# A change to a kernel

A Trainium2 kernel in Tile. Each change is traced through the code before it is run; then its result is given, and at the end why.

## The inputs

From the reference program:

~~~python
D_MODEL = 1024
BATCH = 1
SEQ = 1024
DEPTH = 1
N_HEADS = 8
HEAD_DIM = 64
ATTN_WIDTH = N_HEADS * HEAD_DIM
N_IDX_HEADS = 8
IDX_DIM = 64
TOPK_MAX = 256
Q_BLOCK = 128
CONV_CH = 512
CONV_KERNEL = 31
D_FF = -(-8 * D_MODEL // (3 * 256)) * 256
PLE_DIM = 256
EPS = 1e-6
IN_SIZES = (ATTN_WIDTH, ATTN_WIDTH, ATTN_WIDTH, N_IDX_HEADS * IDX_DIM, IDX_DIM,
            N_IDX_HEADS, 2 * CONV_CH, D_MODEL, D_MODEL)
IN_WIDTH = sum(IN_SIZES)
kernel_name = "hybrid_dsa_conformer_gated_block"
_first_inputs = setup_inputs
_narrow_inputs = setup_inputs
~~~

The reference program's inputs, by name, type and shape:

~~~text
x: float32 [1, 1024, 1024]
p: float32 [1, 1, 1024, 256]
g_mix: float32 [1, 1024]
w_in: float32 [1, 1024, 5192]
g_q: float32 [1, 64]
g_k: float32 [1, 64]
conv_w: float32 [1, 31, 1, 512]
conv_b: float32 [1, 512]
conv_ln_g: float32 [1, 512]
conv_ln_b: float32 [1, 512]
w_attn_o: float32 [1, 512, 1024]
w_conv_o: float32 [1, 512, 1024]
w_out: float32 [1, 1024, 1024]
g_ffn: float32 [1, 1024]
w_ffn_gate: float32 [1, 1024, 2816]
w_ffn_up: float32 [1, 1024, 2816]
w_ffn_down: float32 [1, 2816, 1024]
g_ple: float32 [1, 1024]
w_ple_gate: float32 [1, 1024, 1024]
w_ple_proj: float32 [1, 256, 1024]
~~~

## The kernel

This version passes the check below.

~~~python
from contextlib import ExitStack
import numpy as np
import concourse.bacc as bacc
import concourse.bass as bass
import concourse.tile as tile
from concourse import mybir
from concourse._compat import with_exitstack
from concourse.bass_utils import run_bass_kernel_spmd
from concourse.masks import make_identity
F32 = mybir.dt.float32
FR = mybir.dt.float32r
BF16 = mybir.dt.bfloat16
F16 = mybir.dt.float16
I32 = mybir.dt.int32
AF = mybir.ActivationFunctionType
ALU = mybir.AluOpType
PSUM = bass.MemoryType.PSUM
DRAM = bass.MemoryType.DRAM
P = 128
S = 1024
D = 1024
H = 512
NH = 8
HD = 64
CC = 512
TAPS = 31
TOPK = 256
EPS = 1e-6
BIG = 3.0e38
NEG = -1.0e30
MASKED = 1.5e38
PSCALE = 4096.0
UNITS = 39
WBUFS = 3
RAWS = 2
SQ_N = (2, 2, 2, 2, 0, 0, 0, 0)
IX1 = (0, 0, 1, 1, 1, 1, 1, 1)
IXT = (0, 2, 2, 2, 2, 2, 3, 3)
MIX = 'iic' * 12
T_C, C_C = (2, 2, 2), (4, 4, 4)
T_G, G_C = 2, (4,) * 16
T_K, K_C = 3, (4, 4, 4, 4)
V_C, V_NORM = (5, 5, 50, 50), (0, 0, 0, 1)
FILL = (2, 2, 2, 2, 2, 1, 1, 1)
FIRST = (0, 1)
PAIRS = tuple(range(2, 22, 2))
CHUNKS = ((0, 1, 2, 3), (4, 5, 6, 7), (8, 9, 10, 11), (12, 13, 14, 15), (20, 21), (16, 17, 18, 19))
DOWN = [0, 4, 8, 12, 16, 18]
V_MIX, V_FFN, V_PLE = 0, 8, 16
V_GQ, V_GK = 24, 25
V_CB, V_LG, V_LB = 26, 30, 34
V_CW = 38
V_N = 38 + 4 * TAPS
@with_exitstack
def tile_layer(ctx: ExitStack, tc: tile.TileContext, A, out):
    nc = tc.nc
    pe, dve, act, pool, sp = nc.tensor, nc.vector, nc.scalar, nc.gpsimd, nc.sync
    cp = ctx.enter_context(tc.tile_pool(name="const", bufs=1))
    up = ctx.enter_context(tc.tile_pool(name="units", bufs=UNITS))
    gp = ctx.enter_context(tc.tile_pool(name="psg", bufs=2, space=PSUM))
    mp = ctx.enter_context(tc.tile_pool(name="psm", bufs=3, space=PSUM))
    fp = ctx.enter_context(tc.tile_pool(name="psf", bufs=1, space=PSUM))
    dp = ctx.enter_context(tc.tile_pool(name="spill", bufs=1, space=DRAM))
    cnt = [0]
    def nm(s):
        cnt[0] += 1
        return f"{s}_{cnt[0]}"
    def U(name="u", dt=F32, shape=(P, S)):
        return up.tile(list(shape), dt, tag="u", name=nm(name))
    def UW(tag, dt=FR):
        return up.tile([P, S], dt, tag=tag, name=nm(tag), bufs=RAWS if tag == "raw" else WBUFS)
    def C(shape, dt=F32, name="c"):
        n = nm(name)
        return cp.tile(list(shape), dt, tag=n, name=n)
    def PG():
        return gp.tile([P, S], F32, tag="g", name=nm("g"))
    def PM(shape=(P, 512)):
        return mp.tile(list(shape), F32, tag="m", name=nm("m"))
    vecs = C((P, V_N), name="vecs")
    ident = C((P, P), name="ident")
    make_identity(nc, ident)
    ones = C((P, 1), name="ones")
    pool.memset(ones, 1.0)
    mhalf = C((P, 16), name="mhalf")
    pool.memset(mhalf, -0.5)
    headsel = C((P, 2), name="headsel")
    pool.memset(headsel, 0.0)
    for u in range(2):
        pool.memset(headsel[64 * u:64 * u + 64, u:u + 1], 1.0)
    def pump(gen, k=1):
        for _ in range(k):
            next(gen, None)
    def chain(*gens):
        for g in gens:
            yield from g
    def mv(dst, src):
        sp.dma_start(dst.bitcast(F32), src.bitcast(F32))
    def vec(c):
        return vecs[:, c:c + 1]
    def load_w(src):
        n = src.shape[-1]
        raw = UW("raw", F32)[:, :n]
        sp.dma_start(raw, src)
        return raw
    def split_w(raw, lo_eng, keep):
        n = raw.shape[-1]
        hi, lo = (U("wk", FR), U("wk", FR)) if keep else (UW("whi")[:, :n], UW("wlo")[:, :n])
        act.activation(hi, raw, AF.Copy)
        lo_eng.tensor_tensor(lo, raw, hi.bitcast(F32), op=ALU.subtract)
        return hi, lo
    HV = [slice(0, 512), slice(512, 1024)]
    plan, loaded, made = [], [], []
    def want(name, i=None, eng=None, keep=False):
        plan.append((name, i, eng or dve, keep))
    def load(n):
        while len(loaded) < min(n, len(plan)):
            n_, i_ = plan[len(loaded)][:2]
            loaded.append(load_w(A[n_] if i_ is None else A[n_][i_]))
    def stage(n):
        while len(made) < min(n, len(plan)):
            load(len(made) + 1)
            made.append(split_w(loaded[len(made)], *plan[len(made)][2:]))
    def weights(name, i=None, ahead=2):
        at_ = weights.at
        assert plan[at_][:2] == (name, i), (plan[at_], name, i)
        stage(at_ + ahead)
        load(at_ + ahead + 1)
        weights.at += 1
        t = made[at_]
        made[at_] = None
        return t
    weights.at = 0
    def split_x(hi, lo, x, lo_eng=None):
        act.activation(hi, x, AF.Copy)
        (lo_eng or dve).tensor_tensor(lo, x, hi.bitcast(F32), op=ALU.subtract)
    def gemm(groups, W, X, k0=0, k1=None, fill=None, per=()):
        K = len(W)
        for k in range(k0, K if k1 is None else k1):
            if fill is not None:
                pump(fill, per[k])
            for t, (wi, xi) in enumerate(((0, 0), (0, 1), (1, 0))):
                for ps, sl in groups:
                    pe.matmul(ps, lhsT=W[k][wi], rhs=X[k][xi][:, sl],
                              start=(k == 0 and t == 0), stop=(k == K - 1 and t == 2))
    def halves(ps):
        return [(ps[:, 0:512], slice(0, 512)), (ps[:, 512:1024], slice(512, 1024))]
    def wk(wt, K, off=0, width=P, stride=P):
        return [(wt[0][:, off + k * stride: off + k * stride + width],
                 wt[1][:, off + k * stride: off + k * stride + width]) for k in range(K)]
    def rstd_of(sumsq_ps, scale, width):
        ms = up.tile([P, 16], F32, tag="s64", name=nm("ms"), bufs=4)[:, :width]
        dve.tensor_scalar(ms, sumsq_ps, scale, EPS, op0=ALU.mult, op1=ALU.add)
        r = up.tile([P, 16], F32, tag="s64", name=nm("r"), bufs=4)[:, :width]
        pool.tensor_tensor(r, ms, mhalf[:, :width], op=ALU.pow)
        return r
    def colsum(x, tbs):
        ps = PM()
        for i, tb in enumerate(tbs):
            pe.matmul(ps[:, i:i + 1], lhsT=x[:, tb * P:(tb + 1) * P], rhs=ones,
                      start=True, stop=True)
        return ps[:, :len(tbs)]
    def replicate(r, n):
        reps = []
        for h in range(0, n, 4):
            ps = PM()
            for i in range(4):
                pe.transpose(ps[:, i * P:(i + 1) * P], r[:, h + i:h + i + 1].to_broadcast([P, P]), ident)
            reps.append(ps)
        return reps
    def accum_sq(ss, x, sl):
        sq = U("sq")
        act.activation(sq[:, sl], x[:, sl], AF.Square)
        if ss[0] is None:
            ss[0] = sq
        else:
            dve.tensor_tensor(ss[0][:, sl], ss[0][:, sl], sq[:, sl], op=ALU.add)
    def rms_stats(acc, hs):
        tbs = list(range(hs[0] * 4, hs[-1] * 4 + 4))
        return rstd_of(colsum(acc, tbs), 1.0 / D, len(tbs))
    def rms_apply(xs, gcol, hs, HI, LO, r):
        sl = slice(hs[0] * 512, hs[-1] * 512 + 512)
        rep = replicate(r, 4 * len(hs))
        h, prev = None, None
        for k in range(len(xs) + 1):
            if k < len(xs):
                h = U("h")
                for r_, hf in zip(rep, hs):
                    s_ = HV[hf]
                    dve.scalar_tensor_tensor(h[:, s_], xs[k][:, s_], vec(gcol + k), r_, op0=ALU.mult, op1=ALU.mult)
            if prev is not None:
                split_x(HI[k - 1][:, sl], LO[k - 1][:, sl], prev[:, sl], pool if k % 2 else dve)
            prev = h
            yield
    for i in range(2):
        want("w_pp", i)
    want("w_kiwi")
    for i in range(4):
        want("w_qi", i)
    for i in range(4):
        want("w_ca", i)
        want("w_cg", i)
    for n in range(8):
        want("w_ga", n)
        want("w_gc", n)
    for name in ("w_k", "w_v", "w_q", "w_co", "w_ao"):
        for i in range(4):
            want(name, i, pool if name in ("w_co", "w_ao") else dve)
    for i in range(16):
        want("w_out", i % 8, dve)
    for f in FIRST:
        want("w_fg", f, dve, True)
        want("w_fu", f, dve, True)
    xs = []
    spill_pw = []
    hhi = [U("hhi", FR) for _ in range(8)]
    hlo = [U("hlo", FR) for _ in range(8)]
    hT = list(zip(hhi, hlo))
    gqk = C((P, 1), name="gqk")
    wi = C((P, 8, 8), name="wi")
    ppw = []
    def x_loads(n):
        for _ in range(n):
            t = U("x")
            sp.dma_start(t, A["xT"][len(xs)])
            xs.append(t)
    def pw_block(n, pT, then):
        ps = PG()
        wt = wk(ppw[n // 4], 2, off=(n % 4) * 256)
        if n:
            gemm(halves(ps), wt, pT)
        else:
            for h in halves(ps):
                gemm([h], wt, pT)
        then()
        o = U("pw")
        if n in (1, 3):
            dve.tensor_copy(o, ps)
        else:
            act.activation(o, ps, AF.Copy)
        d = dp.tile([P, S], F32, tag=f"pw{n}", name=nm("pw"))
        sp.dma_start(d, o)
        spill_pw.append(d)
    def start():
        pin = [[U("p")[:, 0:512] for _ in range(2)] for _ in HV]
        ws = [slice(0, 256), slice(256, 1024)]
        raws = [U("pw"), UW("raw", F32)]
        for i in range(2):
            sp.dma_start(pin[i][0], A["pT"][0][:, HV[i]])
            sp.dma_start(raws[i][:, ws[i]], A["w_pp"][0][:, ws[i]])
            sp.dma_start(pin[i][1], A["pT"][1][:, HV[i]])
        loaded.append(None)
        x_loads(4)
        load(2)
        x_loads(4)
        sp.dma_start(vecs, A["vecs"])
        load(3)
        whi, wlo = UW("whi"), UW("wlo")
        made.append((whi, wlo))
        pT = [(U("phi", FR), U("plo", FR)) for _ in range(2)]
        for i, sl in enumerate(HV):
            split_x(whi[:, ws[i]], wlo[:, ws[i]], raws[i][:, ws[i]])
            for k in range(2):
                split_x(pT[k][0][:, sl], pT[k][1][:, sl], pin[i][k], pool if i else dve)
        ppw.append(weights("w_pp", 0, 1))
        acc = [None]
        sqs = list(xs)
        def between(n):
            if n == 2:
                stage(2)
            for _ in range(SQ_N[n]):
                accum_sq(acc, sqs.pop(0), slice(0, S))
        for n in range(8):
            if n == 4:
                ppw.append(weights("w_pp", 1, 1))
            pw_block(n, pT, lambda: between(n))
            if n == 4:
                r0 = rms_stats(acc[0], (0, 1))
                dve.tensor_tensor(gqk, vec(V_GQ), vec(V_GK), op=ALU.mult)
            if n == 5:
                stage(3)
                load(4)
            if n == 7:
                stage(4)
                load(5)
            if n == 5:
                ap_ = rms_apply(xs, V_MIX, (0, 1), hhi, hlo, r0)
            if n >= 5:
                pump(ap_)
        return ap_
    kih = U("kih", FR)
    kil = U("kil", FR)
    wiT = U("wiT")
    def first_blocks(ap_):
        wt = weights("w_kiwi")
        ps = PG()
        gk = [(ps[0:72, HV[0]], HV[0]), (ps[0:72, HV[1]], HV[1])]
        wk_ = wk(wt, 8, width=72, stride=72)
        wq = weights("w_qi", 0, 1)
        pq = PG().rearrange("p (a b) -> p a b", a=2)
        for k in range(8):
            if k == 5:
                stage(5)
                load(6)
            pump(ap_, 1 if k < 7 else 9)
            if k < 5:
                gemm(gk, wk_, hT, k, k + 1)
                gemm(qi_groups(pq), wk(wq, 8), hT, k, k + 1)
        gemm(gk, wk_, hT, 5)
        act.activation(kih[0:64], ps[0:64], AF.Copy)
        dve.tensor_tensor(kil[0:64], ps[0:64], kih[0:64].bitcast(F32), op=ALU.subtract)
        mv(kih[64:128], kih[0:64])
        mv(kil[64:128], kil[0:64])
        dve.tensor_copy(wiT[0:8], ps[64:72])
        gemm(qi_groups(pq), wk(wq, 8), hT, 5)
        qi_out(0, pq)
    def qi_groups(ps):
        return [(ps[:, 0, 0:384], slice(256, 640)), (ps[:, 1, 0:384], slice(640, 1024))]
    def qi_out(j, ps):
        hi, lo = U("qih", FR), U("qil", FR)
        hv = hi[:, 0:768].rearrange("p (a b) -> p a b", a=2)
        lv = lo[:, 0:768].rearrange("p (a b) -> p a b", a=2)
        act.activation(hv, ps[:, :, 0:384], AF.Copy)
        dve.tensor_tensor(lv, ps[:, :, 0:384], hv.bitcast(F32), op=ALU.subtract)
        for u in range(2):
            q = qis[2 * j + u]
            rows = slice(64 * u, 64 * u + 64)
            mv(q[0:64, 0:768], hi[rows, 0:768])
            mv(q[64:128, 0:768], lo[rows, 0:768])
    keep = C((P, P), name="keep")
    pool.memset(keep, MASKED)
    pool.affine_select(out=keep, in_=keep, pattern=[[-1, P]], compare_op=ALU.is_ge,
                       fill=-MASKED, base=0, channel_multiplier=1)
    bias = {b: C((P, P * (b + 1)), BF16, name="bias") for b in range(8)}
    for b in range(2):
        pool.memset(bias[b], 0.0)
        blk = bias[b][:, P * b: P * b + P]
        pool.affine_select(out=blk, in_=blk, pattern=[[-1, P]], compare_op=ALU.is_ge,
                           fill=NEG, base=0, channel_multiplier=1)
    YB = list(range(2, 8))
    yt = {}
    for bs in ((7,), (6,), (5,), (4, 2), (3,)):
        t = U("Y")
        at_ = 0
        for b in bs:
            yt[b] = t[:, at_:at_ + P * (b + 1)]
            at_ += P * (b + 1)
    def ysl(b):
        return yt[b]
    def spans(n):
        n = max(n, 256)
        return (1, n) if n <= 512 else (2, n // 2)
    def view(ps, n):
        a, w = spans(n)
        return ps.rearrange("p (a b) -> p a b", a=2)[:, 0:a, 0:w]
    def idx_head(b, h):
        n = P * (b + 1)
        a, w = spans(n)
        for i in range(a):
            ks = slice(i * w, (i + 1) * w)
            ps = PM()[:, :w]
            for t, kk in enumerate((kih, kil)):
                pe.matmul(ps, lhsT=qis[h][:, P * b - 256: P * b - 128], rhs=kk[:, ks], start=(t == 0), stop=(t == 1))
            y = ysl(b)[:, ks]
            rel = U("rel")[:, :w]
            act.activation(rel, ps, AF.Relu, scale=HD ** -0.5)
            if h == 0:
                dve.tensor_scalar(y, rel, wi[:, b, 0:1], None, op0=ALU.mult)
            else:
                dve.scalar_tensor_tensor(y, rel, wi[:, b, h:h + 1], y, op0=ALU.mult, op1=ALU.add)
        if h == NH - 1:
            d = ysl(b)[:, P * b:]
            dve.tensor_tensor(d, d, keep, op=ALU.min)
    def idx_scores(bs, hs):
        for h in hs:
            for b in bs:
                idx_head(b, h)
                yield
    ix1 = [idx_scores((7, 6, 5), (2 * j, 2 * j + 1)) for j in range(4)]
    ix2 = idx_scores((4, 3, 2), range(NH))
    qis = [U("qis", FR) for _ in range(NH)]
    def qi_block(j):
        wt = weights("w_qi", j)
        ps = PG().rearrange("p (a b) -> p a b", a=2)
        gemm(qi_groups(ps), wk(wt, 8), hT, fill=ix1[j - 2] if j > 1 else None, per=IX1)
        if j == 1:
            pw = PM()
            for tb in range(8):
                pe.transpose(pw[:, tb * 8:tb * 8 + 8], wiT[0:8, tb * P:(tb + 1) * P], ident[0:8, 0:8])
            dve.tensor_scalar(wi.rearrange("p a b -> p (a b)"), pw[:, 0:64], float(NH) ** -0.5, None, op0=ALU.mult)
        qi_out(j, ps)
    junk = C((P, S), BF16, name="junk")
    junka = C((P, S), BF16, name="junka")
    EXPS = (126, 63, 32, 16, 8, 4, 2, 1)
    class Search:
        def __init__(self, YB, on_act):
            self.YB, self.on_act, nb = YB, on_act, len(YB)
            self.cn, self.sg, self.kk, self.lim, self.tr, self.d, self.base = (
                C((P, nb), name=n) for n in ("cn", "sg", "kk", "lim", "tr", "d", "base"))
            pool.memset(self.tr, 2.0 ** -126)
        def signs(self, i):
            b, c = self.YB[i], slice(i, i + 1)
            y, n = ysl(b), P * (b + 1)
            dve.tensor_scalar(junk[:, :n], y, 0.0, 0.0, op0=ALU.is_ge, op1=ALU.add, accum_out=self.cn[:, c])
            dve.tensor_scalar(self.d[:, c], self.cn[:, c], float(TOPK), None, op0=ALU.is_ge)
            dve.tensor_scalar(self.sg[:, c], self.d[:, c], 2.0, -1.0, op0=ALU.mult, op1=ALU.add)
            dve.tensor_scalar(y, y, self.sg[:, c], None, op0=ALU.mult)
            dve.tensor_scalar(self.kk[:, c], self.d[:, c], float(n - 2 * TOPK + 1), float(TOPK),
                              op0=ALU.mult, op1=ALU.add)
            two, less = (2.0, float(-2 - n)) if self.on_act else (1.0, -1.0)
            dve.tensor_scalar(self.lim[:, c], self.kk[:, c], two, less, op0=ALU.mult, op1=ALU.add)
        def count(self):
            for i, b in enumerate(self.YB):
                n, c = P * (b + 1), slice(i, i + 1)
                if self.on_act:
                    act.activation(junka[:, :n], ysl(b), AF.Sign, scale=-1.0, bias=self.tr[:, c],
                                   accum_out=self.cn[:, c])
                else:
                    dve.tensor_scalar(junk[:, :n], ysl(b), self.tr[:, c], 0.0, op0=ALU.is_lt, op1=ALU.add,
                                      accum_out=self.cn[:, c])
            dve.tensor_tensor(self.d, self.cn, self.lim, op=ALU.is_le)
        def step(self, i):
            self.count()
            if i == 0:
                dve.tensor_tensor(self.tr, self.tr, self.d, op=ALU.mult)
                dve.tensor_scalar(self.tr, self.tr, 2.0 ** EXPS[0], None, op0=ALU.mult)
            elif i <= 8:
                this, nxt = EXPS[i - 1], EXPS[i] if i < 8 else 0
                yes, no = 2.0 ** nxt, 2.0 ** (nxt - this)
                dve.tensor_scalar(self.d, self.d, yes - no, no, op0=ALU.mult, op1=ALU.add)
                dve.tensor_tensor(self.tr, self.tr, self.d, op=ALU.mult)
                if i == 8:
                    dve.tensor_copy(self.base, self.tr)
                    dve.tensor_scalar(self.tr, self.tr, 1.5, None, op0=ALU.mult)
            else:
                dve.scalar_tensor_tensor(self.d, self.d, -1.0 if i == 31 else -0.5, self.base, op0=ALU.add, op1=ALU.mult)
                dve.scalar_tensor_tensor(self.tr, self.d, 2.0 ** (8 - i), self.tr, op0=ALU.mult, op1=ALU.add)
        def settle(self):
            if self.on_act:
                for i, b in enumerate(self.YB):
                    n, c = P * (b + 1), slice(i, i + 1)
                    dve.tensor_scalar(junk[:, :n], ysl(b), self.tr[:, c], 0.0, op0=ALU.is_le, op1=ALU.add,
                                      accum_out=self.cn[:, c])
                dve.tensor_tensor(self.d, self.cn, self.kk, op=ALU.is_lt)
                dve.scalar_tensor_tensor(self.d, self.d, 0.75 * 2.0 ** -23, self.tr, op0=ALU.mult, op1=ALU.mult)
                dve.tensor_tensor(self.tr, self.tr, self.d, op=ALU.add)
            dve.tensor_tensor(self.tr, self.tr, self.sg, op=ALU.mult)
        def mask(self, i):
            b, c = self.YB[i], slice(i, i + 1)
            n = P * (b + 1)
            dve.tensor_scalar(ysl(b), ysl(b), self.sg[:, c], None, op0=ALU.mult)
            gteq = U("gteq", BF16, (P, 2 * S))
            gt, eq = gteq[:, :n], gteq[:, S:S + n]
            dve.tensor_scalar(gt, ysl(b), self.tr[:, c], 0.0, op0=ALU.is_gt, op1=ALU.add, accum_out=self.cn[:, c])
            dve.tensor_scalar(self.kk[:, c], self.cn[:, c], -1.0, float(TOPK), op0=ALU.mult, op1=ALU.add)
            dve.tensor_scalar(eq, ysl(b), self.tr[:, c], None, op0=ALU.is_equal)
            pre = junk.bitcast(F16)[:, :n]
            dve.tensor_tensor_scan(pre, eq, eq, 0.0, op0=ALU.add, op1=ALU.bypass)
            dve.scalar_tensor_tensor(eq, pre, self.kk[:, c], eq, op0=ALU.is_le, op1=ALU.mult)
            dve.scalar_tensor_tensor(eq, eq, -1.0, gt, op0=ALU.add, op1=ALU.add)
            dve.tensor_scalar(bias[b], eq, -NEG, None, op0=ALU.mult)
    def search(bs, on_act):
        s = Search(bs, on_act)
        for i in range(len(bs)):
            s.signs(i)
        yield
        for i in range(32):
            s.step(i)
            yield
        s.settle()
        for i in range(len(bs)):
            s.mask(i)
            yield
    glu = []
    cain = {}
    def conv_a(j, fill=None, per=()):
        wa = weights("w_ca", j)
        ps = PG()
        gemm(halves(ps), wk(wa, 8), hT, fill=fill, per=per)
        a = U("ca")
        act.activation(a, ps, AF.Copy)
        cain[j] = a
    def conv_g(j, fill=None, per=()):
        wg = weights("w_cg", j)
        ps = PG()
        gemm(halves(ps), wk(wg, 8), hT, fill=fill, per=per)
        s = U("cs")
        act.activation(s, ps, AF.Sigmoid)
        g = U("glu")
        pool.tensor_tensor(g, cain.pop(j), s, op=ALU.mult)
        glu.append(g)
    cacc = {}
    def tap(j, i):
        sh = TAPS - 1 - i
        return glu[j][:, :S - sh], slice(sh, S), vec(V_CW + j * TAPS + i)
    def conv_taps(j, taps):
        acc = U("cacc")
        cacc[j] = acc
        act.activation(acc, glu[j], AF.Identity, scale=tap(j, TAPS - 1)[2], bias=vec(V_CB + j))
        for i in taps:
            g, sl, w = tap(j, i)
            dve.scalar_tensor_tensor(acc[:, sl], g, w, acc[:, sl], op0=ALU.mult, op1=ALU.add)
            yield
    def conv_norm():
        ys = [cacc[j] for j in range(4)]
        t1, t2 = U("t1"), U("t2")
        dve.tensor_tensor(t1, ys[0], ys[1], op=ALU.add)
        dve.tensor_tensor(t2, ys[2], ys[3], op=ALU.add)
        dve.tensor_tensor(t1, t1, t2, op=ALU.add)
        yield
        cs = colsum(t1, range(8))
        mu = up.tile([P, 16], F32, tag="s64", name=nm("mu"), bufs=4)[:, :8]
        dve.tensor_scalar(mu, cs, 1.0 / CC, None, op0=ALU.mult)
        yield
        rep = replicate(mu, 8)
        acc = [None]
        for j in range(4):
            for sl, r_ in zip(HV, rep):
                dve.tensor_tensor(ys[j][:, sl], ys[j][:, sl], r_, op=ALU.subtract)
            accum_sq(acc, ys[j], slice(0, S))
        yield
        r = rstd_of(colsum(acc[0], range(8)), 1.0 / CC, 8)
        yield
        rep = replicate(r, 8)
        for j in range(4):
            for sl, r_ in zip(HV, rep):
                dve.tensor_tensor(ys[j][:, sl], ys[j][:, sl], r_, op=ALU.mult)
        for j in range(4):
            act.activation(ys[j], ys[j], AF.Silu, scale=vec(V_LG + j), bias=vec(V_LB + j))
            hi, lo = U("chi", FR), U("clo", FR)
            dve.tensor_copy(hi, ys[j])
            pool.tensor_tensor(lo, ys[j], hi.bitcast(F32), op=ALU.subtract)
            cT.append((hi, lo))
    cT = []
    VW = 2 + 3 * HD
    vall = []
    def v_block(j):
        wt = weights("w_v", j)
        ps = PG()
        gemm(halves(ps), wk(wt, 8), hT)
        vt = U("vt")
        act.activation(vt, ps, AF.Copy)
        return vt
    def v_turn(j, vt):
        pt = PG()
        for tb in range(8):
            pe.transpose(pt[:, tb * P:(tb + 1) * P], vt[:, tb * P:(tb + 1) * P], ident)
        pv = pt.rearrange("p (t h c) -> p t h c", t=8, h=2)
        r = U("vr")
        rv = r.rearrange("p (t h c) -> p t h c", t=8, h=2)
        for u in range(2):
            vv = U("vall", BF16, (P, 8, VW))
            pool.memset(vv[:, :, 0:2], 1.0)
            parts = [vv[:, :, 2 + 64 * i: 66 + 64 * i] for i in range(3)]
            act.activation(parts[0], pv[:, :, u], AF.Copy)
            dve.tensor_tensor(rv[:, :, u], pv[:, :, u], parts[0], op=ALU.subtract)
            act.activation(parts[1], rv[:, :, u], AF.Copy)
            dve.tensor_tensor(parts[2], rv[:, :, u], parts[1], op=ALU.subtract)
            vall.append(vv)
    spill_g = {}
    def gate_block(which, n):
        wt = weights("w_gc" if which else "w_ga", n)
        ps = PG()
        gemm(halves(ps), wk(wt, 8), hT)
        s = U("sg")
        act.activation(s, ps, AF.Sigmoid)
        d = dp.tile([P, S], F32, tag=f"sg{which}{n}", name=nm("sgd"))
        sp.dma_start(d, s)
        spill_g[which, n] = d
    qd, kd = [], []
    def to_dram(hi, lo, dst, name):
        ds = []
        for t, part in ((hi, "h"), (lo, "l")):
            tag = nm(name + part)
            d = dp.tile([P, S], FR, tag=tag, name=tag)
            mv(d, t)
            ds.append(d)
        dst.append(ds)
    rq, nrq = [], []
    def qk_gemm(which, j):
        wt = weights("w_k" if which else "w_q", j)
        ps = PG()
        gemm(halves(ps), wk(wt, 8), hT)
        sq = U("sq")
        act.activation(sq, ps, AF.Square)
        if which:
            o = U("k")
            act.activation(o, ps, AF.Copy, scale=gqk)
            return sq, o
        hi, lo = U("qh", FR), U("ql", FR)
        split_x(hi, lo, ps)
        to_dram(hi, lo, qd, "qd")
        return sq, None
    def qk_stats(sq):
        st = PM()
        for tb in range(8):
            pe.matmul(st[:, 2 * tb:2 * tb + 2], lhsT=sq[:, tb * P:(tb + 1) * P], rhs=headsel, start=True, stop=True)
        return rstd_of(st[:, 0:16], 1.0 / HD, 16)
    def q_scales(r):
        for dst, sign in ((rq, 1.0), (nrq, -1.0)):
            t = up.tile([P, 16], F32, tag="rq", name=nm("rq"), bufs=8)
            dve.tensor_scalar(t, r, sign * HD ** -0.5, None, op0=ALU.mult)
            dst.append(t)
    def k_stats(sq, o):
        r = qk_stats(sq)
        rb = U("rb")
        act.activation(rb.rearrange("p (t h c) -> p t h c", t=8, h=2),
                       r.rearrange("p (t h) -> p t h", t=8).unsqueeze(3).to_broadcast([P, 8, 2, HD]), AF.Copy)
        return o, rb
    def k_norm(o, rb):
        for hf, sl in enumerate(HV):
            rp = PM()
            for tb in range(4):
                c = hf * 512 + tb * P
                pe.transpose(rp[:, tb * P:(tb + 1) * P], rb[:, c:c + P], ident)
            dve.tensor_tensor(o[:, sl], o[:, sl], rp, op=ALU.mult)
        hi, lo = U("kh", FR), U("kl", FR)
        split_x(hi, lo, o)
        to_dram(hi, lo, kd, "kd")
    aT = []
    stk = {}
    def att_prep(j):
        (qh, ql), (kh, kl) = qd[j], kd[j]
        for u in range(2):
            rows = slice(64 * u, 64 * u + 64)
            a, b0, b1 = U("qst", FR), U("kst", FR), U("kst", FR)
            mv(a[0:64], qh[rows])
            mv(a[64:128], ql[rows])
            for o in (0, 64):
                mv(b0[o:o + 64], kh[rows])
                mv(b1[o:o + 64], kl[rows])
            stk[2 * j + u] = a, b0, b1
    avs = {}
    class Unit:
        def __init__(self, j, b):
            self.j, self.b, self.n = j, b, P * (b + 1)
            self.a, self.w = spans(self.n)
            self.mx = up.tile([P, 2], F32, tag="s2", name=nm("mx"), bufs=12)
            self.nmx = up.tile([P, 2], F32, tag="s2", name=nm("nmx"), bufs=12)
            self.lg, self.pt, self.o = [None, None], [None, None], None
        def scores(self, u):
            qs, k0, k1 = stk[2 * self.j + u]
            a, w, n, b = self.a, self.w, self.n, self.b
            ps = PG()
            pv = view(ps, n)
            for t, kk in enumerate((k0, k1)):
                for i in range(a):
                    pe.matmul(pv[:, i], lhsT=qs[:, b * P:(b + 1) * P], rhs=kk[:, i * w:(i + 1) * w],
                              start=(t == 0), stop=(t == 1))
            lg = U("lg")
            dve.tensor_tensor_reduce(
                out=lg[:, :n].rearrange("p (a b) -> p a b", a=a), in0=pv[:, :, 0:min(w, n)],
                in1=bias[b].rearrange("p (a b) -> p a b", a=a),
                scale=1.0, scalar=-BIG, op0=ALU.add, op1=ALU.max, accum_out=self.mx[:, u:u + 1])
            self.lg[u] = lg
        def negmax(self):
            dve.tensor_tensor(self.nmx, self.mx, nrq[self.j][:, 2 * self.b:2 * self.b + 2], op=ALU.mult)
        def exp(self, u):
            h = 2 * self.b + u
            lg = self.lg[u][:, :self.n]
            act.activation(lg, lg, AF.Exp, scale=rq[self.j][:, h:h + 1], bias=self.nmx[:, u:u + 1])
        def turn(self, u):
            n, lg = self.n, self.lg[u]
            hl = U("pt", F16, (P, 2 * S))
            hi, lo = hl[:, :S], hl[:, S:]
            for c0 in range(0, n, 512):
                cw = min(512, n - c0)
                pt = PM()
                for c in range(0, cw, P):
                    pe.transpose(pt[:, c:c + P], lg[:, c0 + c:c0 + c + P], ident)
                act.activation(hi[:, c0:c0 + cw], pt[:, :cw], AF.Copy, scale=PSCALE)
                dve.scalar_tensor_tensor(lo[:, c0:c0 + cw], pt[:, :cw], PSCALE, hi[:, c0:c0 + cw],
                                         op0=ALU.mult, op1=ALU.subtract)
            self.pt[u] = hi, lo
            self.lg[u] = None
        def values(self, u):
            if u == 0:
                self.o = PM()
            hi, lo = self.pt[u]
            oo = self.o[:, u * VW:(u + 1) * VW]
            for kb in range(self.b + 1):
                vv = vall[2 * self.j + u][:, kb]
                pe.matmul(oo, lhsT=hi[:, kb * P:(kb + 1) * P], rhs=vv, start=(kb == 0), stop=False)
                pe.matmul(oo[:, 0:130], lhsT=lo[:, kb * P:(kb + 1) * P], rhs=vv[:, 0:130],
                          start=False, stop=(kb == self.b))
            self.pt[u] = None
        def finish(self):
            j = self.j
            if j not in avs:
                avs[j] = U("attn")
            avv = avs[j].rearrange("p (b h c) -> p b h c", b=8, h=2)
            o2 = self.o[:, 0:2 * VW].rearrange("p (u x) -> p u x", u=2)
            rc = up.tile([P, 2], F32, tag="s2", name=nm("rc"), bufs=12)
            dve.reciprocal(rc, o2[:, :, 0])
            sm = U("osum")[:, 0:6 * HD].rearrange("p (u i c) -> p u i c", u=2, i=3)
            for u in range(2):
                act.activation(sm[:, u], o2[:, u, 2:VW].rearrange("p (i c) -> p i c", i=3), AF.Copy,
                               scale=rc[:, u:u + 1])
            pool.tensor_tensor(sm[:, :, 1], sm[:, :, 1], sm[:, :, 2], op=ALU.add)
            pool.tensor_tensor(avv[:, self.b], sm[:, :, 0], sm[:, :, 1], op=ALU.add)
    def att_turn(j, half):
        av = avs[j]
        if len(aT) == j:
            aT.append((U("ahi", FR), U("alo", FR)))
        ps = PM()
        for i in range(4):
            c = half * 512 + i * P
            pe.transpose(ps[:, i * P:(i + 1) * P], av[:, c:c + P], ident)
        return j, half, ps
    def att_split(j, half, ps):
        hi, lo = (t[:, HV[half]] for t in aT[j])
        dve.tensor_copy(hi, ps)
        dve.tensor_tensor(lo, ps, hi.bitcast(F32), op=ALU.subtract)
    spill_c = {}
    def co_blocks():
        def fetch(n):
            g = U("scl")
            sp.dma_start(g, spill_g[1, n])
            return g
        nxt = fetch(0)
        for n2 in range(4):
            wt = weights("w_co", n2)
            for i in range(2):
                n = 2 * n2 + i
                g = nxt
                d = dp.tile([P, S], F32, tag=f"cg{n}", name=nm("cgd"))
                for sl in HV:
                    ps = fp.tile([P, 512], F32, tag="f", name=nm("f"))
                    for k in range(4):
                        gemm([(ps, sl)], wk(wt, 4, off=512 * i), cT, k, k + 1)
                        if k == 3:
                            dve.tensor_tensor(g[:, sl], g[:, sl], ps, op=ALU.mult)
                        if sl == HV[1] and k == 0 and n < 7:
                            nxt = fetch(n + 1)
                        yield
                sp.dma_start(d, g)
                spill_c[n] = d
    ct = chain(*(conv_taps(j, range(TAPS - 1)) for j in range(4)))
    cn_ = conv_norm()
    t1, t2 = search((7, 6, 5, 4), True), search((3, 2), False)
    def mixed():
        for c in MIX:
            pump({"i": ix2, "c": ct}[c])
            yield
    ixt = mixed()
    with tc.manual_schedule():
        first_blocks(start())
        for j in range(1, 4):
            qi_block(j)
        conv_a(0, ix1[2], IX1)
        conv_g(0, ix1[3], IX1)
        for n, f in ((1, conv_a), (2, conv_g), (3, conv_a)):
            f((n + 1) // 2, ixt, IXT)
        pump(ixt, 60)
    for n, f in enumerate((conv_g, conv_a, conv_g)):
        f((n + 1) // 2 + 2)
        pump(t1, T_C[n])
        pump(t2, T_C[n])
        pump(ct, C_C[n])
    for n in range(16):
        gate_block(n % 2, n // 2)
        pump(t1, T_G)
        pump(t2, T_G)
        pump(ct, G_C[n])
    xk, rk = {}, {}
    def k_step(i):
        if i in xk:
            rk[i] = k_stats(*xk.pop(i))
        if i - 1 in rk:
            k_norm(*rk.pop(i - 1))
    for i in range(4):
        xk[i] = qk_gemm(1, i)
        pump(t1, T_K)
        pump(t2, T_K)
        k_step(i - 1)
        pump(ct, K_C[i])
    vt = {}
    for i in range(4):
        vt[i] = v_block(i)
        k_step(3 + i)
        if i:
            v_turn(i - 1, vt.pop(i - 1))
        pump(ct, V_C[i])
        pump(cn_, V_NORM[i])
    xq = {}
    for i in range(4):
        xq[i] = qk_gemm(0, i)
        if i == 0:
            pump(cn_)
            v_turn(3, vt.pop(3))
        else:
            q_scales(qk_stats(xq.pop(i - 1)[0]))
        if i == 2:
            att_prep(0)
        pump(cn_)
    co = co_blocks()
    todo = [(j, b) for j in range(4) for b in (range(7, -1, -1) if j % 2 == 0 else range(8))]
    N = len(todo)
    un = {}
    with tc.manual_schedule():
        for i in range(-2, N + 1):
            new, nxt, cur, old = None, un.get(i + 1), un.get(i), un.pop(i - 1, None)
            if i + 2 < N:
                new = un[i + 2] = Unit(*todo[i + 2])
            if i == 0:
                r3 = qk_stats(xq.pop(3)[0])
            if i == 2:
                q_scales(r3)
            if i % 8 == 2 and i < 24:
                att_prep(i // 8 + 1)
            fill = FILL[cur.b] if 0 <= i < N else 0
            for u in range(2):
                if new:
                    new.scores(u)
                if u < fill:
                    pump(co)
                if 0 <= i < N:
                    cur.turn(u)
                if old:
                    old.values(u)
                if nxt:
                    nxt.exp(u)
                if u + 2 < fill:
                    pump(co)
            if new:
                new.negmax()
            if old:
                old.finish()
            if i > 4 and i % 4 == 1:
                j, odd = (i - 5) // 8, (i - 5) % 8 // 4
                att_split(*att_turn(j, (1 - odd) if j % 2 == 0 else odd))
    pump(co, 64)
    att_split(*att_turn(3, 1))
    mhi, mlo, sg_, cg_ = [], [], {}, {}
    def merge_load(n):
        sg_[n], cg_[n] = U("sal"), U("cgl")
        sp.dma_start(sg_[n], spill_g[0, n])
        sp.dma_start(cg_[n], spill_c[n])
    for n in range(2):
        merge_load(n)
    for n2 in range(4):
        wt = weights("w_ao", n2)
        for i in range(2):
            n = 2 * n2 + i
            if n + 2 < 8:
                merge_load(n + 2)
            g = sg_.pop(n)
            ps = PG()
            gemm(halves(ps), wk(wt, 4, off=512 * i), aT)
            dve.tensor_tensor(g, g, ps, op=ALU.mult)
            dve.tensor_tensor(g, g, cg_.pop(n), op=ALU.add)
            mhi.append(U("mhi", FR))
            mlo.append(U("mlo", FR))
            split_x(mhi[n], mlo[n], g, dve)
    mT = list(zip(mhi, mlo))
    x2, spill_x = [], []
    for n in range(8):
        t = U("x2")
        sp.dma_start(t, A["xT"][n])
        x2.append(t)
        spill_x.append(dp.tile([P, S], F32, tag=f"x2{n}", name=nm("x2d")))
    class Norm:
        def __init__(self, gcol, HI=None, LO=None):
            self.gcol, self.HI, self.LO = gcol, HI, LO
            self.acc, self.r = [None], None
        def square(self, n, sl):
            accum_sq(self.acc, x2[n], sl)
        def stats(self, hf):
            self.r = rms_stats(self.acc[0], (hf,))
        def apply(self, hf):
            pump(rms_apply(x2, self.gcol, (hf,), self.HI, self.LO, self.r), 99)
    XS, B12, B21 = {}, [], []
    def parts(u):
        return u[:, 0:512], u[:, 512:1024]
    def x_unit(dst, a, lo_eng=None):
        u = U("xc", FR)
        split_x(*parts(u), a, lo_eng)
        dst.append(parts(u))
    def xs(i):
        return XS.setdefault(i, [])
    def norm_half(hf, r):
        sl = HV[hf]
        rep = replicate(r, 4)[0]
        yield
        for k in range(9):
            if k < 8:
                h = x2[k][:, sl]
                dve.scalar_tensor_tensor(h, h, vec(V_FFN + k), rep, op0=ALU.mult, op1=ALU.mult)
            if k:
                x_unit((B12 if k < 5 else xs(5)) if hf else (xs(2) if k < 5 else B21), x2[k - 1][:, sl])
            yield
    SUMS = {4: ((4, 0), ALU.subtract, (0, 0)), 3: ((0, 1), ALU.subtract, (4, 1)), 1: ((0, 0), ALU.add, (4, 1)),
            6: ((0, 0), ALU.add, (0, 1)), 7: ((4, 0), ALU.add, (4, 1))}
    def sum_units(*iks, lo_eng=None):
        todo = []
        for j, (i, k) in enumerate(iks):
            (p, u), op, (q, v) = SUMS[i]
            if j % 2 == 0:
                t = U("xsum")
            a = t[:, HV[j % 2]]
            dve.tensor_tensor(a, x2[p + k][:, HV[u]], x2[q + k][:, HV[v]], op=op)
            todo.append((xs(i), a))
        for dst, a in todo:
            x_unit(dst, a, lo_eng)
    nf = [Norm(V_FFN) for _ in range(2)]
    def out_block(n, hf, before=None):
        wt = weights("w_out", n)
        pump(before or iter(()), 2)
        ps = PG()
        gemm([(ps[:, 0:512], HV[hf])], wk(wt, 8), mT)
        dve.tensor_tensor(x2[n][:, HV[hf]], x2[n][:, HV[hf]], ps[:, 0:512], op=ALU.add)
        nf[hf].square(n, HV[hf])
        sp.dma_start(spill_x[n][:, HV[hf]], x2[n][:, HV[hf]])
    for n in range(8):
        out_block(n, 0)
    spill_h = {}
    def hidden(f, s, sl):
        if f not in spill_h:
            spill_h[f] = dp.tile([P, S], F32, tag=f"hd{f}", name=nm("hd"))
        sp.dma_start(spill_h[f][:, sl], s[:, sl])
    firsts = {}
    def gate_up(f, s, hf, X, between=()):
        sl, half = HV[hf], slice(0, 512)
        between = [b or (lambda: None) for b in between] + [lambda: None] * (3 - len(between))
        for name in ("w_fg", "w_fu"):
            if (name, f) not in firsts:
                firsts[name, f] = weights(name, f)
            wt = firsts[name, f]
            ps = PG()
            if name == "w_fg":
                gemm([(ps[:, half], half)], wk(wt, 8), X, 0, 5)
                between[0]()
                gemm([(ps[:, half], half)], wk(wt, 8), X, 5)
                act.activation(s[:, sl], ps[:, half], AF.Silu)
                between[1]()
            else:
                gemm([(ps[:, half], half)], wk(wt, 8), X)
                dve.tensor_tensor(s[:, sl], s[:, sl], ps[:, half], op=ALU.mult)
                hidden(f, s, sl)
                between[2]()
    raws = {}
    def pair_load(m):
        name, i = m
        ra, rb = UW("raw", F32), UW("raw", F32)
        for t, c, j in ((ra, 0, 0), (ra, 1, 1), (rb, 0, 1), (rb, 1, 0)):
            sp.dma_start(t[:, HV[c]], A[name][i + c][:, HV[j]])
        raws[m] = ra, rb
    pairs = {}
    def pair_make(m, lo34_eng=None):
        ra, rb = raws.pop(m)
        if m[0] == "w_fg":
            h52, h34, lo52, lo34 = UW("whi"), UW("whi"), UW("wlo"), UW("wlo")
        else:
            h52, h34, lo52, lo34 = (U("w2", FR) for _ in range(4))
        ds, one, h67, lo67 = U("wd"), U("one", FR), UW("whi"), UW("wlo")
        L, R = HV
        split_x(h34, lo34, ra, lo34_eng)
        dve.tensor_tensor(ds[:, L], ra[:, L], ra[:, R], op=ALU.add)
        split_x(one[:, L], one[:, R], ds[:, L])
        dve.tensor_tensor(ds[:, L], rb[:, R], ra[:, L], op=ALU.subtract)
        dve.tensor_tensor(ds[:, R], ra[:, R], rb[:, L], op=ALU.subtract)
        dve.tensor_tensor(rb, rb, ra, op=ALU.add)
        split_x(h52, lo52, rb)
        split_x(h67, lo67, ds)
        pairs[m] = {5: (h52[:, L], lo52[:, L]), 2: (h52[:, R], lo52[:, R]),
                    3: (h34[:, L], lo34[:, L]), 4: (h34[:, R], lo34[:, R]),
                    1: (one[:, L], one[:, R]),
                    6: (h67[:, L], lo67[:, L]), 7: (h67[:, R], lo67[:, R])}
    def strassen(m, then={}):
        W = pairs.pop(m)
        L, R = HV
        s, r0, r1 = U("s25"), U("c0"), U("c1")
        def product(ps, i):
            gemm([(ps, slice(0, 512))], wk(W[i], 4), XS[i])
        def others(i):
            then.get(i, lambda: None)()
        p24 = PG()
        product(p24[:, L], 2)
        act.activation(s[:, L], p24[:, L], AF.Copy)
        product(p24[:, R], 4)
        dve.tensor_tensor(r1[:, L], s[:, L], p24[:, R], op=ALU.add)
        others(4)
        p53 = PG()
        product(p53[:, L], 5)
        act.activation(s[:, R], p53[:, L], AF.Copy)
        dve.tensor_tensor(r0[:, L], p24[:, R], s[:, R], op=ALU.subtract)
        product(p53[:, R], 3)
        dve.tensor_tensor(r0[:, R], s[:, R], p53[:, R], op=ALU.add)
        dve.tensor_tensor(r1[:, R], p53[:, R], s[:, L], op=ALU.subtract)
        others(3)
        ps = PM()
        product(ps, 1)
        dve.tensor_tensor(r0[:, L], r0[:, L], ps, op=ALU.add)
        dve.tensor_tensor(r1[:, R], r1[:, R], ps, op=ALU.add)
        others(1)
        ps = PM()
        product(ps, 6)
        dve.tensor_tensor(r1[:, R], r1[:, R], ps, op=ALU.add)
        ps = PM()
        product(ps, 7)
        dve.tensor_tensor(r0[:, L], r0[:, L], ps, op=ALU.subtract)
        return r0, r1
    gate = {}
    def gated(m, rr):
        if m[0] == "w_fg":
            for t in rr[::-1]:
                act.activation(t, t, AF.Silu)
            gate[m[1]] = rr
        else:
            g = gate.pop(m[1])
            for u in (1, 0):
                dve.tensor_tensor(g[u], g[u], rr[u], op=ALU.mult)
                hidden(m[1] + u, g[u], slice(0, S))
    ms = [(name, i) for i in PAIRS for name in ("w_fg", "w_fu")]
    with tc.manual_schedule():
        nh = None
        for n in range(8):
            out_block(n, 1, nh)
            if n == 0:
                nf[0].stats(0)
            if n == 1:
                nh = norm_half(0, nf[0].r)
                pump(nh)
        pump(nh, 9)
        hs = [U("sil") for _ in FIRST]
        one_of = lambda i, lo_eng=None: lambda: sum_units(*((i, k) for k in range(4)), lo_eng=lo_eng)
        def later_half():
            pump(norm_half(1, nf[1].r), 99)
        def pair0():
            pair_load(ms[0])
            one_of(4, pool)()
        def pair1():
            pair_load(ms[1])
        def six_seven(k):
            sum_units((6, k), (7, k), (6, k + 1))
            sum_units((7, k + 1), lo_eng=pool)
        gate_up(FIRST[0], hs[0], 0, xs(2) + B21, (lambda: nf[1].stats(1), later_half))
        gate_up(FIRST[1], hs[1], 0, xs(2) + B21, (None, pair0))
        gate_up(FIRST[0], hs[0], 1, B12 + xs(5), (None, one_of(3, pool), lambda: pair_make(ms[0])))
        gate_up(FIRST[1], hs[1], 1, B12 + xs(5), (None, one_of(1), pair1))
        gated(ms[0], strassen(ms[0], {4: lambda: six_seven(0), 3: lambda: six_seven(2), 1: lambda: pair_make(ms[1], pool)}))
    pair_load(ms[2])
    aa = {}
    def hidden_load(ci, fs=None):
        for f in fs or CHUNKS[ci]:
            h, hi, lo = U("hd"), U("fah", FR), U("fal", FR)
            sp.dma_start(h, spill_h[f])
            split_x(hi, lo, h)
            aa.setdefault(ci, []).append((hi, lo))
    def x2_load():
        for n in range(8):
            x2[n] = U("x2")
            sp.dma_start(x2[n], spill_x[n])
    for ci, fs in enumerate(CHUNKS):
        for i in list(range(len(fs))) * (2 if ci == len(CHUNKS) - 1 else 1):
            want("w_fd", DOWN[ci] + i, dve)
    for i in range(16):
        want("w_pg", i % 8, dve)
    for j, m in enumerate(ms[1:-1], 1):
        pair_make(ms[j + 1])
        gated(m, strassen(m, {3: lambda: pair_load(ms[j + 2])} if j + 2 < len(ms) else {}))
    def down(ci, hs, between={}):
        fs = CHUNKS[ci]
        m = len(fs)
        pern = 8 // m
        sl = slice(hs[0] * 512, hs[-1] * 512 + 512)
        for n in range(8):
            between.get(n, lambda: None)()
            if n % pern == 0:
                wt = weights("w_fd", DOWN[ci] + n // pern)
            ps = PG()
            gemm([(ps[:, HV[h]], HV[h]) for h in hs], wk(wt, m, off=n % pern * m * P), aa[ci])
            dve.tensor_tensor(x2[n][:, sl], x2[n][:, sl], ps[:, sl], op=ALU.add)
            yield n
    def load_next(ci, at_):
        return {n: (lambda f=f: hidden_load(ci + 1, (f,))) for n, f in zip(at_, CHUNKS[ci + 1])}
    with tc.manual_schedule():
        def back(*fs):
            return lambda: hidden_load(0, fs)
        stage(1)
        load(2)
        gated(ms[-1], strassen(ms[-1], {4: back(*CHUNKS[0][:2]), 3: back(*CHUNKS[0][2:])}))
        x2_load()
        for ci in range(len(CHUNKS) - 1):
            for _ in down(ci, (0, 1), load_next(ci, (2, 3, 5, 6))):
                pass
    phi = [U("phi", FR) for _ in range(8)]
    plo = [U("plo", FR) for _ in range(8)]
    np_ = [Norm(V_PLE, phi, plo) for _ in range(2)]
    ci = len(CHUNKS) - 1
    for hf in range(2):
        for n in down(ci, (hf,)):
            np_[hf].square(n, HV[hf])
            if hf and n == 1:
                np_[0].stats(0)
            if hf and n == 3:
                np_[0].apply(0)
    gT = list(zip(phi, plo))
    for hf in range(2):
        sl = HV[hf]
        for n in range(8):
            wt = weights("w_pg", n)
            pwl = U("pwl")
            sp.dma_start(pwl[:, sl], spill_pw[n][:, sl])
            ps, s, o = PG(), U("psig"), U("o")
            parts = 2 if hf and n == 7 else 1
            w = 512 // parts
            for c in range(sl.start, sl.stop, w):
                cs = slice(c, c + w)
                pc = ps[:, c - sl.start:c - sl.start + w]
                gemm([(pc, cs)], wk(wt, 8), gT)
                if hf == 0 and n == 0:
                    np_[1].stats(1)
                if hf == 0 and n == 2:
                    np_[1].apply(1)
                act.activation(s[:, cs], pc, AF.Sigmoid)
                dve.tensor_tensor(s[:, cs], s[:, cs], pwl[:, cs], op=ALU.mult)
                dve.tensor_tensor(o[:, cs], s[:, cs], x2[n][:, cs], op=ALU.add)
                sp.dma_start(out[n][:, cs], o[:, cs])
def _blocks(w, cols):
    K, N = w.shape
    w = w.reshape(K // P, P, N // cols, cols)
    return np.ascontiguousarray(w.transpose(2, 1, 0, 3)).reshape(N // cols, P, (K // P) * cols)
def _pairs(b, m):
    n = b.shape[0]
    return np.ascontiguousarray(b.reshape(n // m, m, P, -1).transpose(0, 2, 1, 3)).reshape(n // m, P, -1)
def arrays(inputs):
    i = {k: np.asarray(v) for k, v in inputs.items()}
    w = i["w_in"][0]
    cut = {}
    at = 0
    for name, n in (("w_q", H), ("w_k", H), ("w_v", H), ("w_qi", H), ("w_kiwi", HD + 8), ("w_ca", CC), ("w_cg", CC),
                    ("w_ga", D), ("w_gc", D)):
        cut[name] = w[:, at:at + n]
        at += n
    a = {}
    a["xT"] = np.ascontiguousarray(i["x"][0].T).reshape(8, P, S)
    a["pT"] = np.ascontiguousarray(i["p"][0, 0].T).reshape(2, P, S)
    for name, m in cut.items():
        a[name] = _blocks(m, HD + 8 if name == "w_kiwi" else P)
    a["w_kiwi"] = a["w_kiwi"][0]
    a["w_pp"] = _pairs(_blocks(i["w_ple_proj"][0], P), 4)
    a["w_co"] = _pairs(_blocks(i["w_conv_o"][0], P), 2)
    a["w_ao"] = _pairs(_blocks(i["w_attn_o"][0], P), 2)
    a["w_out"] = _blocks(i["w_out"][0], P)
    a["w_fg"] = _blocks(i["w_ffn_gate"][0], P)
    a["w_fu"] = _blocks(i["w_ffn_up"][0], P)
    wd = i["w_ffn_down"][0]
    a["w_fd"] = np.concatenate([_pairs(_blocks(wd[fs[0] * P:(fs[-1] + 1) * P], P), 8 // len(fs)) for fs in CHUNKS])
    a["w_pg"] = _blocks(i["w_ple_gate"][0], P)
    def cols(v):
        return v.reshape(-1, P).T
    gq, gk = i["g_q"][0], i["g_k"][0]
    cw = i["conv_w"][0][:, 0]
    a["vecs"] = np.ascontiguousarray(np.concatenate(
        [cols(i["g_mix"][0]), cols(i["g_ffn"][0]), cols(i["g_ple"][0]),
         cols(np.concatenate([gq, gq])), cols(np.concatenate([gk, gk])),
         cols(i["conv_b"][0]), cols(i["conv_ln_g"][0]), cols(i["conv_ln_b"][0])]
        + [cw[:, j * P:(j + 1) * P].T for j in range(4)], axis=1))
    return a
def kernel(**inputs):
    nc = bacc.Bacc("TRN2", target_bir_lowering=False, num_devices=1)
    arr = arrays(inputs)
    aps = {k: nc.dram_tensor(k, v.shape, mybir.dt.from_np(v.dtype), kind="ExternalInput").ap() for k, v in arr.items()}
    out = nc.dram_tensor("out_0_dram", (8, P, S), F32, kind="ExternalOutput").ap()
    with tile.TileContext(nc, schedule_with_timeline_sim=True) as tc:
        tile_layer(tc, aps, out)
    r = run_bass_kernel_spmd(nc, [arr], core_ids=[0])
    o = r.results[0]["out_0_dram"]
    return np.ascontiguousarray(o.reshape(D, S).T).reshape(1, S, D)
~~~

## The check

Each version is built for the chip and then run in the instruction-level simulator with its race detector on. The run must end, and the outputs must be finite and agree with the reference within bounds. A version can fail by a data race, a semaphore race, a deadlock, NaN or inf, wrong values, a read of memory that it has not written, or a refusal by the build. The simulator fills memory that was never written with NaN and refuses most reads of bytes that still belong to an earlier tile. Tile gives a tile its slot at its first write; tiles of one tag take their slots in the order in which the code first writes them, while other ready work may be reordered; a deadlock over slots is found when the kernel is built.

## Change 1, to the kernel above

~~~diff
--- before.py
+++ after.py
@@ -549,7 +549,7 @@
         rv = r.rearrange("p (t h c) -> p t h c", t=8, h=2)
         for u in range(2):
             vv = U("vall", BF16, (P, 8, VW))
-            pool.memset(vv[:, :, 0:2], 1.0)
+            dve.tensor_tensor(vv[:, :, 0:2], pv[:, :, u, 0:2], pv[:, :, u, 0:2], op=ALU.is_equal)
             parts = [vv[:, :, 2 + 64 * i: 66 + 64 * i] for i in range(3)]
             act.activation(parts[0], pv[:, :, u], AF.Copy)
             dve.tensor_tensor(rv[:, :, u], pv[:, :, u], parts[0], op=ALU.subtract)
~~~

### Trace

1. The diff has one hunk, in `v_turn`. `pool.memset(vv[:, :, 0:2], 1.0)` becomes `dve.tensor_tensor(vv[:, :, 0:2], pv[:, :, u, 0:2], pv[:, :, u, 0:2], op=ALU.is_equal)`. It touches the SBUF tile `vv` (tag "u", BF16, (128, 8, 194)), columns 0 and 1 of each of 8 blocks. It now also reads the PSUM tile `pt` (tag "g", two banks) through `pv`, twice in one instruction. Engine moves from GpSimd to VectorE. No semaphore is written by hand.

2. Shapes. `pt` is [128, 1024]; `pv = pt.rearrange("p (t h c) -> p t h c", t=8, h=2)` gives [128, 8, 2, 64]. `pv[:, :, u, 0:2]` is [128, 8, 2], with steps 128 and 1. `vv[:, :, 0:2]` is [128, 8, 2], with steps 194 and 1. The shapes agree, and for u = 1 the last element read is 7*128 + 64 + 1 = 961, inside 1024.

3. Are the bytes written before the read? The eight `pe.transpose(pt[:, tb * P:(tb + 1) * P], ...)` fill columns 0 to 1023 in the code above the loop. Tile tracks the read after write on `pt`, so VectorE waits for TensorE. For u = 0, t = 0 the columns are 0 and 1, from tb = 0; for t = 7 they are 896 and 897, from tb = 7. This closes: every read column is written.

4. Meaning of the values. Each finite element compared with itself gives 1.0, exact in BF16. `v_block` fills `vt` from a finite projection, so no NaN makes a 0. In `values`, `vv` columns 0:2 feed the denominator, and `dve.reciprocal(rc, o2[:, :, 0])` reads column 0. On arithmetic alone, the ones are the same as from the memset.

5. Are the operands legal for VectorE and PSUM? Both `in0` and `in1` are tensor inputs in PSUM. The Trainium skill's PSUM page states that a VectorE instruction may take at most one tensor input from PSUM; given two, the chip reads the second as zeros and reports no error. The page exempts pointer scalars and two match-instruction pairs, and `tensor_tensor` with `is_equal` is neither. On the chip the compare would be v == 0, giving 0.0 for almost every v.

6. Does another instruction in the kernel use the form with two PSUM inputs? `dve.tensor_tensor(rv[:, :, u], pv[:, :, u], parts[0], ...)` has one PSUM and one SBUF input. `split_x(hi, lo, ps)` pairs PSUM with `hi` in SBUF. `dve.tensor_tensor(r1[:, L], s[:, L], p24[:, R], ...)` follows `act.activation(s[:, L], p24[:, L], AF.Copy)`, which copies one product out first. In `strassen`, `s[:, R]` is likewise made by a copy before `p24[:, R]` is combined with it. The passing code thus gives no evidence that two PSUM inputs are accepted; it spends ScalarE copies to avoid them.

7. How would the fault show? Two routes are possible. If the builder enforces the one-PSUM-input rule, the build refuses the instruction. If it does not and the simulator models the silent zero, column 0 holds v == 0, mostly 0.0; the denominators become 0, `reciprocal` gives inf, and 0 weights or inf products give non-finite outputs. If neither models it, the result equals the memset's. No printed line shows which of these the builder does. A rule about an operand's memory is checkable from the access patterns when the instruction is made, before any run.

8. Ordering of the rest. `act.activation(parts[0], pv[:, :, u], AF.Copy)` writes columns 2 to 65 of `vv` and reads the same `pt`. VectorE and ScalarE may not touch one bank × quadrant at once, and Tile serializes same-bank accesses of two engines within a tensor. That closes the collision question.

9. Slots. `vv` formerly got its slot at the memset, which had no input. Now its first write waits for the transposes. In the code, `r = U("vr")` is called earlier, but its first write comes after `vv`'s first write for u = 0 in both versions, so the order of first writes in tag "u" is unchanged. `pt` already must be held until the later reads of `pv` for u = 1, so the release of the "g" slot is not tied to anything new. No cycle arises.

10. Weighing. Shapes, values on paper, write-before-read, bank order and slots close. The operand pair in PSUM does not: it breaks a stated hardware rule on every schedule. It is met first at construction of the instruction, so a refusal by the build ranks first; non-finite values through the zero denominator rank next, and a pass is left only if neither the builder nor the simulator holds the rule. The forecast is a refusal by the build.

Verdict before the run: the build refuses it (chance of passing: 15 in 100).

### Result

The version was refused by the build.

~~~text
AssertionError: tensor_tensor: in0 and in1 cannot both be in PSUM; an instruction reads at most one non-scalar input from PSUM (copy one to SBUF first)
  line 1166, in kernel: tile_layer(tc, aps, out)
  line 781, in tile_layer: v_turn(i - 1, vt.pop(i - 1))
  line 552, in v_turn: dve.tensor_tensor(vv[:, :, 0:2], pv[:, :, u, 0:2], pv[:, :, u, 0:2], op=ALU.is_equal)
~~~

## Trying a fix

Step 5 found this fault: at line 552, in `v_turn`, `in0` and `in1` are both `pv[:, :, u, 0:2]` in PSUM, where one is allowed. A repair must bring one exact float32 copy into SBUF; `rv` already has that shape and dtype.

~~~diff
--- before.py
+++ after.py
@@ -550,5 +550,6 @@
         for u in range(2):
             vv = U("vall", BF16, (P, 8, VW))
-            dve.tensor_tensor(vv[:, :, 0:2], pv[:, :, u, 0:2], pv[:, :, u, 0:2], op=ALU.is_equal)
+            dve.tensor_copy(rv[:, :, u, 0:2], pv[:, :, u, 0:2])
+            dve.tensor_tensor(vv[:, :, 0:2], pv[:, :, u, 0:2], rv[:, :, u, 0:2], op=ALU.is_equal)
             parts = [vv[:, :, 2 + 64 * i: 66 + 64 * i] for i in range(3)]
             act.activation(parts[0], pv[:, :, u], AF.Copy)
~~~

The compare now has one PSUM and one SBUF input, and an exact float32 copy makes each finite element equal, so the ones stand. Tile orders copy, compare and the later overwrite of `rv`. The new risk is slots: `r` is first written before `vv`, and `vv` waits for the transposes. No tile is added and no wait points backwards, so a pass is likely. Chance of passing: 91 in 100.

The patched version passed the check.

The run confirms that the build accepts the compare with one PSUM input and that its ones pass the check; it was not run on a chip. The patch cures the fault and keeps the VectorE compare, at one more VectorE instruction per `u`. "A repair must bring one exact float32 copy" is false: the SBUF tile `vt` compared with itself would also obey the limit. No other place needs mending.

## Why change 1 failed

The limit counts tensor inputs by memory: a VectorE instruction reads at most one from PSUM, by the message and the Trainium skill's PSUM page. Naming the same bytes twice still makes two inputs, and neither is a per-partition scalar. Before the change nothing here could break it, since `pool.memset(vv[:, :, 0:2], 1.0)` reads no tensor.

On a chip. The build refuses this version, so no program exists and nothing reaches a chip.

The trace in hindsight. The forecast was right. Step 5 decided it by applying the one-PSUM-input limit and testing the page's exemptions; step 6 rightly found that the two-input instructions it cites pair PSUM with SBUF. Step 4 is false in "`vv` columns 0:2 feed the denominator": only column 0 does, through `o2[:, :, 0]`, while `finish` otherwise reads `2:VW`, so the sum that the matmuls make from column 1 is never read. Step 7 left open whether the builder holds the rule; the message settles that it does. Its zero-denominator route was not run. Step 9's order of first writes holds for the change, but in the patched version `r` is written before the first `vv`, and the build found no deadlock.

To carry over. When a VectorE instruction gains operands, trace each tensor input back to its pool and count those in PSUM, leaving out pointer scalars and the match-instruction pairs that step 5 names: at most one may be there, and two views of the same bytes count as two. The build refused two in this `tensor_tensor`.
